# Smaller gathered-row token set (48 instead of 64), block-contiguous score scratch with new element indices, and rms scaling moved from queries to scores

A Trainium2 kernel in Tile, reviewed for correctness before it was run.

## The reference

~~~python
import math
import jax, jax.numpy as jnp
from jax import lax
import numpy as np
D_MODEL = 2048
BATCH = 1
SEQ = 256
DEPTH = 1
POOL_WINDOWS = (2, 4, 8, 16)
N_POOL_GROUPS = len(POOL_WINDOWS)
POOL_WIDTH = D_MODEL // 2
POOL_GROUP_WIDTH = POOL_WIDTH // N_POOL_GROUPS
POOL_OUT_GROUP = D_MODEL // N_POOL_GROUPS
GMLP_HEADS = 8
GMLP_HEAD_DIM = 128
GMLP_WIDTH = GMLP_HEADS * GMLP_HEAD_DIM
CHUNK = 128
IN_WIDTH = POOL_WIDTH + 2 * GMLP_WIDTH + 2 * D_MODEL
PEER_HEADS = 8
N_KEYS = 128
N_EXPERTS = N_KEYS * N_KEYS
QUERY_DIM = 256
HALF_DIM = QUERY_DIM // 2
TOPK = 16
TOKEN_BLOCK = 128
EPS = 1e-6
kernel_name = "hybrid_pool_sgu_peer_block"
def rms_norm(x, g):
    xf = x.astype(jnp.float32)
    y = xf * lax.rsqrt(jnp.mean(xf * xf, axis=-1, keepdims=True) + EPS)
    return (y * g.astype(jnp.float32)).astype(x.dtype)
def layer_norm(x, g, b):
    xf = x.astype(jnp.float32)
    mu = jnp.mean(xf, axis=-1, keepdims=True)
    var = jnp.mean(jnp.square(xf - mu), axis=-1, keepdims=True)
    y = (xf - mu) * lax.rsqrt(var + EPS)
    return (y * g.astype(jnp.float32) + b.astype(jnp.float32)).astype(x.dtype)
def pool_mixer(a, pool_scale, w_pool):
    B, S, _ = a.shape
    af = a.astype(jnp.float32)
    csum = jnp.cumsum(af, axis=1)
    pos1 = jnp.arange(1, S + 1, dtype=jnp.float32)
    groups = []
    for gi, w in enumerate(POOL_WINDOWS):
        sl = slice(gi * POOL_GROUP_WIDTH, (gi + 1) * POOL_GROUP_WIDTH)
        cg = csum[..., sl]
        prev = jnp.pad(cg, ((0, 0), (w, 0), (0, 0)))[:, :S]
        cnt = jnp.minimum(pos1, float(w))[None, :, None]
        groups.append((cg - prev) / cnt - af[..., sl])
    pooled = jnp.concatenate(groups, axis=-1) * pool_scale.astype(jnp.float32)
    pooled = pooled.astype(a.dtype).reshape(B, S, N_POOL_GROUPS, POOL_GROUP_WIDTH)
    y = jnp.einsum('bsgc,gcd->bsgd', pooled, w_pool)
    return y.reshape(B, S, D_MODEL)
def sgu_mixer(u, v, ln_v_g, ln_v_b, w_s, b_s, w_gproj):
    B, S, _ = u.shape
    u = jax.nn.gelu(u)
    v = layer_norm(jax.nn.gelu(v), ln_v_g, ln_v_b)
    nc = S // CHUNK
    v = v.reshape(B, nc, CHUNK, GMLP_HEADS, GMLP_HEAD_DIM)
    mask = jnp.tril(jnp.ones((CHUNK, CHUNK), dtype=w_s.dtype))
    sv = jnp.einsum('hts,bnshd->bnthd', w_s * mask[None], v)
    sv = sv + jnp.transpose(b_s)[None, None, :, :, None]
    y = u.reshape(B, nc, CHUNK, GMLP_HEADS, GMLP_HEAD_DIM) * sv
    return y.reshape(B, S, GMLP_WIDTH) @ w_gproj
def peer_ffn(h, w_q, sub_keys, expert_u, expert_v):
    B, S, D = h.shape
    q = (h @ w_q).astype(jnp.float32).reshape(B, S, PEER_HEADS, 2, HALF_DIM)
    kf = sub_keys.astype(jnp.float32)
    s1 = jnp.einsum('bshk,hnk->bshn', q[..., 0, :], kf[:, 0])
    s2 = jnp.einsum('bshk,hnk->bshn', q[..., 1, :], kf[:, 1])
    t1, i1 = lax.top_k(s1, TOPK)
    t2, i2 = lax.top_k(s2, TOPK)
    cand = (t1[..., :, None] + t2[..., None, :]).reshape(B, S, PEER_HEADS, TOPK * TOPK)
    cand_idx = (i1[..., :, None] * N_KEYS + i2[..., None, :]).reshape(B, S, PEER_HEADS, TOPK * TOPK)
    ts, ti = lax.top_k(cand, TOPK)
    idx = jnp.take_along_axis(cand_idx, ti, axis=-1)
    gate = jax.nn.softmax(ts, axis=-1)
    T = B * S
    E = PEER_HEADS * TOPK
    nb = T // TOKEN_BLOCK
    xb = h.reshape(nb, TOKEN_BLOCK, D)
    ib = idx.reshape(nb, TOKEN_BLOCK, E)
    gb = gate.reshape(nb, TOKEN_BLOCK, E).astype(h.dtype)
    def block(args):
        xt, it, gt = args
        ue = expert_u[it]
        ve = expert_v[it]
        act = jax.nn.gelu(jnp.einsum('td,ted->te', xt, ue))
        return jnp.einsum('te,ted->td', gt * act, ve)
    y = lax.map(block, (xb, ib, gb))
    return y.reshape(B, S, D)
def setup_inputs(seed: int = 0) -> dict:
    key = jax.random.key(seed)
    ks = jax.random.split(key, 20)
    f32 = jnp.float32
    nrm = lambda k, shape, s: jax.random.normal(k, shape, f32) * s
    x = nrm(ks[0], (BATCH, SEQ, D_MODEL), 1.0)
    norm1_g = 1.0 + nrm(ks[1], (D_MODEL,), 0.02)
    w_in = nrm(ks[2], (D_MODEL, IN_WIDTH), D_MODEL ** -0.5)
    b_gate = nrm(ks[3], (2 * D_MODEL,), 0.02)
    pool_scale = 1.0 + nrm(ks[4], (POOL_WIDTH,), 0.02)
    w_pool = nrm(ks[5], (N_POOL_GROUPS, POOL_GROUP_WIDTH, POOL_OUT_GROUP), POOL_GROUP_WIDTH ** -0.5)
    ln_v_g = 1.0 + nrm(ks[6], (GMLP_WIDTH,), 0.02)
    ln_v_b = nrm(ks[7], (GMLP_WIDTH,), 0.02)
    w_s = nrm(ks[8], (GMLP_HEADS, CHUNK, CHUNK), 0.5 * CHUNK ** -0.5)
    b_s = 1.0 + nrm(ks[9], (GMLP_HEADS, CHUNK), 0.02)
    w_gproj = nrm(ks[10], (GMLP_WIDTH, D_MODEL), GMLP_WIDTH ** -0.5)
    w_out = nrm(ks[11], (D_MODEL, D_MODEL), D_MODEL ** -0.5)
    norm2_g = 1.0 + nrm(ks[12], (D_MODEL,), 0.02)
    w_q = nrm(ks[13], (D_MODEL, PEER_HEADS * QUERY_DIM), D_MODEL ** -0.5)
    sub_keys = nrm(ks[14], (PEER_HEADS, 2, N_KEYS, HALF_DIM), HALF_DIM ** -0.5)
    expert_u = nrm(ks[15], (N_EXPERTS, D_MODEL), D_MODEL ** -0.5)
    expert_v = nrm(ks[16], (N_EXPERTS, D_MODEL), PEER_HEADS ** -0.5)
    final_g = 1.0 + nrm(ks[17], (D_MODEL,), 0.02)
    return {"x": x, "norm1_g": norm1_g, "w_in": w_in, "b_gate": b_gate,
            "pool_scale": pool_scale, "w_pool": w_pool, "ln_v_g": ln_v_g, "ln_v_b": ln_v_b,
            "w_s": w_s, "b_s": b_s, "w_gproj": w_gproj, "w_out": w_out,
            "norm2_g": norm2_g, "w_q": w_q, "sub_keys": sub_keys,
            "expert_u": expert_u, "expert_v": expert_v, "final_g": final_g}
def reference(x, norm1_g, w_in, b_gate, pool_scale, w_pool, ln_v_g, ln_v_b,
              w_s, b_s, w_gproj, w_out, norm2_g, w_q, sub_keys,
              expert_u, expert_v, final_g):
    P, G, D = POOL_WIDTH, GMLP_WIDTH, D_MODEL
    for _ in range(DEPTH):
        h = rms_norm(x, norm1_g)
        z = h @ w_in
        y_pool = pool_mixer(z[..., :P], pool_scale, w_pool)
        y_sgu = sgu_mixer(z[..., P:P + G], z[..., P + G:P + 2 * G],
                          ln_v_g, ln_v_b, w_s, b_s, w_gproj)
        gates = jax.nn.sigmoid(z[..., P + 2 * G:] + b_gate)
        merged = gates[..., :D] * y_pool + gates[..., D:] * y_sgu
        x = x + merged @ w_out
        x = x + peer_ffn(rms_norm(x, norm2_g), w_q, sub_keys, expert_u, expert_v)
    return rms_norm(x, final_g)
_first_inputs = setup_inputs
def setup_inputs(seed=0):
    import zlib
    import numpy as np
    out = dict(_first_inputs(seed))
    spreads = {}
    factors = {'norm1_g': 2.721,
     'b_gate': 4.872,
     'pool_scale': 14.565,
     'ln_v_g': 50.315,
     'ln_v_b': 52.376,
     'b_s': 18.639,
     'final_g': 7.998,
     'norm2_g': 8.0,
     'expert_u': 2.784}
    for name, (base, spread) in spreads.items():
        noise = np.random.default_rng([zlib.crc32(name.encode()), seed]).standard_normal(out[name].shape)
        drawn = base * np.exp(spread * noise) if base else spread * noise
        out[name] = __import__('jax').numpy.asarray(drawn.astype(out[name].dtype))
    for name, factor in factors.items():
        out[name] = (out[name] * factor).astype(out[name].dtype)
    return out
_drawn_inputs = setup_inputs
def setup_inputs(seed=0):
    import zlib
    import numpy as np
    out = dict(_drawn_inputs(seed))
    spreads = {}
    factors = {'pool_scale': 15.25,
     'ln_v_g': 16.133,
     'ln_v_b': 16.115,
     'b_s': 15.205,
     'final_g': 8.002,
     'norm2_g': 8.0}
    for name, (base, spread) in spreads.items():
        noise = np.random.default_rng([zlib.crc32(name.encode()), seed]).standard_normal(out[name].shape)
        drawn = base * np.exp(spread * noise) if base else spread * noise
        out[name] = __import__('jax').numpy.asarray(drawn.astype(out[name].dtype))
    for name, factor in factors.items():
        out[name] = (out[name] * factor).astype(out[name].dtype)
    return out
~~~

## The kernel before

This version passed the check below.

~~~python
from contextlib import ExitStack
import concourse.bass as bass
import concourse.tile as tile
from concourse import mybir
from concourse.masks import make_identity
from concourse._compat import with_exitstack
F32 = mybir.dt.float32
F32R = mybir.dt.float32r
F16 = mybir.dt.float16
U32 = mybir.dt.uint32
AF = mybir.ActivationFunctionType
ALU = mybir.AluOpType
AX = mybir.AxisListType
PSUM = bass.MemoryType.PSUM
P = 128
D = 2048
KC = D // P
T = 256
TB = T // P
NH = 8
TOPK = 16
NK = 128
EPS = 1e-6
WINDOWS = (2, 4, 8, 16)
NEG = -3.0e38
GP = 1024
HG = 512
RAW_BUFS = 6
BUFS = 5
AHEAD = 4
WARM = 10
GT = 16
NG = 64
ND = T - NG
REP = P // GT
GQ = 32
NQ = P // GQ
ROWS = 5
PACE = 4.5
FIRST_PACE = 6
LAST_PACE = 3
LEAD = 3
KB = 4
HELD = 2
SHARE = (2, 3)
USHARE = (0, 1)
TK_CREDIT = 0.95
V_CREDIT = 1.5
CREDIT = 0.5
class Stream:
    def __init__(self, nc, raw, hi, lo):
        self.nc = nc
        self.pools = (raw, hi, lo)
        self.src = []
        self.raw = {}
        self.parts = {}
        self.ld = self.sp = self.at = 0
        self.ahead = AHEAD
        self.share = (0, 1)
        self.before = {}
    def add(self, ap):
        self.src.append(ap)
    def load(self):
        i = self.ld
        if i in self.before:
            self.before.pop(i)()
        t = self.pools[0].tile([P, GP], F32, name="raw")
        src = self.src[i]
        if i == 0:
            for f in range(2):
                self.nc.sync.dma_start(t[:, f * HG:(f + 1) * HG], src[:, f * HG:(f + 1) * HG])
        else:
            self.nc.sync.dma_start(t, src)
        self.raw[i] = t
        self.ld += 1
    def split(self):
        i, f = divmod(self.sp, 2)
        if self.ld <= i:
            self.load()
        t = self.raw[i][:, f * HG:(f + 1) * HG]
        if f:
            self.raw.pop(i)
        h = self.pools[1].tile([P, HG], F32R, name="hi")
        l = self.pools[2].tile([P, HG], F32R, name="lo")
        self.nc.scalar.copy(h, t)
        eng = self.nc.gpsimd if self.sp % self.share[1] < self.share[0] else self.nc.vector
        eng.tensor_sub(l, t, h.bitcast(F32))
        self.parts[self.sp] = (h, l)
        self.sp += 1
    def next(self):
        n = len(self.src)
        while self.sp < min(2 * n, self.at + 1 + self.ahead):
            self.split()
        while self.ld < min(n, (self.sp + 1) // 2 + RAW_BUFS - 1):
            self.load()
        r = self.parts.pop(self.at)
        self.at += 1
        return r
@with_exitstack
def block_kernel(ctx: ExitStack, tc: tile.TileContext,
                 xT, norm1, w_v, w_in, b_gate, pool_scale, w_pool, ln_g, ln_b, w_sT, b_s,
                 w_gproj, w_out, norm2, w_q, keysT, exp_u, exp_rows, exp_v, final_g, out):
    nc = tc.nc
    V = nc.vector
    S = nc.scalar
    ctx.enter_context(tc.manual_schedule())
    def pool(stack, name, bufs=1, **kw):
        return stack.enter_context(tc.tile_pool(name=name, bufs=bufs, reuse_waits="tile", **kw))
    s_dram = nc.dram_tensor("s_scratch", (NK * P, ND), F32, kind="Internal").ap()
    const = pool(ctx, "const")
    hp = pool(ctx, "hp")
    rawp = pool(ctx, "rawp", RAW_BUFS)
    hip = pool(ctx, "hip", BUFS)
    lop = pool(ctx, "lop", BUFS)
    ps_stack = ExitStack()
    psA = pool(ps_stack, "psA", 6, space=PSUM)
    psY = pool(ps_stack, "psY", 2, space=PSUM)
    st = Stream(nc, rawp, hip, lop)
    for nb in range(2):
        for kq in range(8):
            st.add(w_v[nb, kq])
    for n in range(16):
        for half in range(2):
            st.add(w_in[n, half])
    for m in range(16):
        for half in range(2):
            st.add(w_in[16 + m, half])
        for half in range(2):
            st.add(w_in[32 + m, half])
        if m % 4 == 0:
            st.add(w_pool[m // 4])
        st.add(w_gproj[m])
    for w in (w_out, w_q):
        for m in range(16):
            for half in range(2):
                st.add(w[m, half])
    for i in range(NK):
        for half in range(2):
            st.add(exp_u[i, half])
    def bank():
        return psA.tile([P, 512], F32, name="acc")
    epst = const.tile([P, 1], F32, name="epst")
    V.memset(epst, EPS)
    warm = const.tile([P, 1], F32, name="warm")
    S.activation(warm, epst, AF.Gelu_apprx_tanh)
    with tc.tile_pool(name="wz", bufs=1, side="right") as wzp:
        wz = wzp.tile([P, 512], F16, name="wz")
        V.memset(wz, 0.0)
        wp = bank()
        for _ in range(WARM):
            nc.tensor.matmul(wp, wz[:, 0:P], wz, start=True, stop=True)
    hhl = hp.tile([P, KC, 2, T], F32R, name="hhl")
    hhi, hlo = hhl[:, :, 0], hhl[:, :, 1]
    xt = hp.tile([P, KC, T], F32, name="xt")
    iota = const.tile([P, NK], F16, name="iota")
    nc.gpsimd.iota(iota, pattern=[[1, NK]], base=0, channel_multiplier=0,
                   allow_small_or_imprecise_dtypes=True)
    rstd2 = const.tile([P, T], F32, name="rstd2")
    side = []
    late = []
    timed = []
    credit = [0.0]
    jobs = []
    fetched = []
    clock = [0, False, FIRST_PACE]
    def step():
        if fetched:
            job, r = fetched.pop(0)
            job[1](r)
        while jobs and len(fetched) < ROWS - 1:
            job = jobs.pop(0)
            fetched.append((job, job[0]()))
    def tick():
        if clock[1]:
            clock[0] += 1
            if clock[0] >= clock[2]:
                clock[0] -= clock[2]
                step()
    def work(us=CREDIT):
        for item in list(late):
            item[0] -= 1
            if item[0] <= 0:
                late.remove(item)
                item[1]()
        for item in list(timed):
            item[0] -= 1
            if item[0] <= 0:
                try:
                    item[0] = next(item[1])
                except StopIteration:
                    timed.remove(item)
        tick()
        credit[0] += us
        while side and credit[0] > 0:
            try:
                credit[0] -= next(side[0])
            except StopIteration:
                side.pop(0)
        if not side:
            credit[0] = min(credit[0], 0.0)
    def later(fn, n=1):
        late.append([n, fn])
    def drain():
        while side or late or timed:
            work(10.0)
    def split(src, m, hi, lo, scale=None):
        if scale is None:
            S.copy(hi[:, m], src)
            V.tensor_sub(lo[:, m], src, hi[:, m].bitcast(F32))
        else:
            S.activation(hi[:, m], src, AF.Copy, scale=scale)
            V.scalar_tensor_tensor(lo[:, m], src, scale, hi[:, m].bitcast(F32),
                                   op0=ALU.mult, op1=ALU.subtract)
    def mm3(ps, whi, wlo, ahi, alo, first, last):
        nc.tensor.matmul(ps, whi, ahi, start=first, stop=False)
        nc.tensor.matmul(ps, whi, alo, start=False, stop=False)
        nc.tensor.matmul(ps, wlo, ahi, start=False, stop=last)
    def mm3a(ps, ahi, alo, whi, wlo, first, last):
        nc.tensor.matmul(ps, ahi, whi, start=first, stop=False)
        nc.tensor.matmul(ps, ahi, wlo, start=False, stop=False)
        nc.tensor.matmul(ps, alo, whi, start=False, stop=last)
    def mm2(ps, whi, wlo, act, first, last):
        both = act.rearrange("p f t -> p (f t)")
        if last:
            nc.tensor.matmul(ps[:, :T], wlo, act[:, 0], start=False, stop=False)
        nc.tensor.matmul(ps, whi, both, start=first, stop=last)
        if not last:
            nc.tensor.matmul(ps[:, :T], wlo, act[:, 0], start=False, stop=False)
    def run_b(ps, act, blocks, us=CREDIT, whole=False):
        for k0 in range(0, blocks, 4):
            whi, wlo = st.next()
            for b in range(4):
                k = k0 + b
                w = slice(b * P, (b + 1) * P)
                if whole:
                    mm3(ps[:, :T], whi[:, w], wlo[:, w], act[:, k, 0], act[:, k, 1], k == 0, k == blocks - 1)
                else:
                    mm2(ps, whi[:, w], wlo[:, w], act[:, k], k == 0, k == blocks - 1)
            work(us)
    def joined(pool, ps):
        t = pool.tile([P, T], F32, name="join")
        S.copy(t, ps[:, T:])
        V.tensor_add(t, t, ps[:, :T])
        return t
    mix_stack = ExitStack()
    mix = pool(mix_stack, "mix")
    one1 = mix.tile([1, 2], F32, name="one1")
    nc.gpsimd.memset(one1, 1.0)
    ones = mix.tile([P, P], F32, name="ones")
    nc.gpsimd.memset(ones, 1.0 / D)
    vecs = mix.tile([P, 16 + 16 + 32 + 8], F32, name="vecs")
    g1, g2, bg, psc = vecs[:, 0:16], vecs[:, 16:32], vecs[:, 32:64], vecs[:, 64:72]
    nc.sync.dma_start(g1, norm1)
    def load_x(c):
        nc.sync.dma_start(xt[:, 2 * c:2 * c + 2], xT[:, 2 * c:2 * c + 2])
    for c in range(8):
        st.before[c] = lambda c=c: load_x(c)
    rstd = mix.tile([P, T], F32, name="rstd")
    yhl = mix.tile([P, 8, 2, T], F32R, name="yhl")
    phl = mix.tile([P, 8, 2, T], F32R, name="phl")
    def mean_square(acc, dst):
        ms = bank()
        nc.tensor.matmul(ms[:, :T], ones, acc, start=True, stop=True)
        S.activation(dst, ms[:, :T], AF.Sqrt, bias=epst)
        V.reciprocal(dst, dst)
    sgu_stack = ExitStack()
    sgu = pool(sgu_stack, "sgu")
    sgt = pool(sgu_stack, "sgt", 2)
    vln = sgu.tile([P, TB, 1024], F32, name="vln")
    lngb = sgu.tile([P, 2, 1024], F32, name="lngb")
    wsT = sgu.tile([P, NH, P], F32, name="wsT")
    bsr = sgu.tile([P, NH, P], F32, name="bsr")
    inv = sgu.tile([P, 4, TOPK], F32, name="inv")
    accq = sgu.tile([P, T], F32, name="accq")
    rs = sgu.tile([P, TB], F32, name="rs")
    def squares(k):
        if k == 0:
            S.activation(accq, xt[:, k], AF.Square)
        else:
            sq = sgt.tile([P, T], F32, name="sq")
            S.activation(sq, xt[:, k], AF.Square)
            V.tensor_add(accq, accq, sq)
    def setup():
        for dst, src in ((vecs[:, 16:32], norm2), (bg, b_gate), (psc, pool_scale),
                         (lngb[:, 0], ln_g.to_broadcast([P, 1024])),
                         (lngb[:, 1], ln_b.to_broadcast([P, 1024])), (wsT, w_sT),
                         (bsr, b_s.to_broadcast([P, 1024]).rearrange("p (h t) -> p h t", h=NH))):
            nc.sync.dma_start(dst, src)
        pos = sgt.tile([P, TOPK], F32, name="pos")
        nc.gpsimd.iota(pos, pattern=[[1, TOPK]], base=1, channel_multiplier=0,
                       allow_small_or_imprecise_dtypes=True)
        for g, w in enumerate(WINDOWS):
            V.tensor_scalar(inv[:, g], pos, float(w), None, op0=ALU.min)
        V.reciprocal(inv, inv)
        nc.gpsimd.affine_select(wsT, wsT, pattern=[[0, NH], [1, P]], compare_op=ALU.is_ge,
                                fill=0.0, base=0, channel_multiplier=-1)
    st.load()
    for m in range(2):
        split(xt[:, m], m, hhi, hlo, scale=g1[:, m:m + 1])
    vacc = []
    for nb in range(2):
        st.ahead = AHEAD if nb else 1
        acc = [bank() for _ in range(TB)]
        vacc.append(acc)
        for kq in range(8):
            for k in (2 * kq, 2 * kq + 1):
                whi, wlo = st.next()
                if nb == 0 and k + 2 < KC:
                    split(xt[:, k + 2], k + 2, hhi, hlo, scale=g1[:, k + 2:k + 3])
                for tb in range(TB):
                    ts = slice(tb * P, (tb + 1) * P)
                    mm3a(acc[tb], hhi[:, k, ts], hlo[:, k, ts], whi, wlo, k == 0, k == KC - 1)
            if nb == 0 and kq == 7:
                setup()
            if nb == 1:
                if kq < 4:
                    for k in range(4 * kq, 4 * kq + 4):
                        squares(k)
                elif kq == 5:
                    mean_square(accq, rstd)
                elif kq == 7:
                    pt = bank()
                    for tb in range(TB):
                        nc.tensor.matmul(pt[:, 2 * tb:2 * tb + 2], rstd[0:1, tb * P:(tb + 1) * P], one1,
                                         start=True, stop=True)
                    V.tensor_copy(rs, pt[:, 0:4:2])
    for nb in range(2):
        for tb in range(TB):
            S.activation(vln[:, tb, nb * 512:(nb + 1) * 512], vacc[nb][tb], AF.Gelu_apprx_tanh,
                         scale=rs[:, tb:tb + 1])
    def layer_norm():
        mvs, sds = [], []
        for tb in range(TB):
            stats = sgt.tile([P, 2, 6], F32, name="stats")
            for nb in range(2):
                V.bn_stats(stats[:, nb], vln[:, tb, nb * 512:(nb + 1) * 512])
                yield 0.6
            mv = sgt.tile([P, 2], F32, name="mv")
            V.bn_aggr(mv, stats)
            mvs.append(mv)
        for tb in range(TB):
            sd = sgt.tile([P, 1], F32, name="sd")
            S.activation(sd, mvs[tb][:, 1:2], AF.Sqrt, bias=epst)
            sds.append(sd)
        yield 0.3
        for tb in range(TB):
            V.reciprocal(sds[tb], sds[tb])
            V.tensor_scalar(vln[:, tb], vln[:, tb], mvs[tb][:, 0:1], sds[tb], op0=ALU.subtract, op1=ALU.mult)
            yield 0.8
            for f in range(2):
                s = slice(f * 512, (f + 1) * 512)
                V.tensor_mul(vln[:, tb, s], vln[:, tb, s], lngb[:, 0, s])
                yield 0.6
                V.tensor_add(vln[:, tb, s], vln[:, tb, s], lngb[:, 1, s])
                yield 0.6
    side.append(layer_norm())
    for c in range(8):
        ps = bank()
        run_b(ps, hhl, KC, 0.3, whole=True)
        z = sgt.tile([P, 16 + T], F32, name="z")
        nc.gpsimd.memset(z[:, 0:16], 0.0)
        V.tensor_mul(z[:, 16:], ps[:, :T], rstd)
        g = c // 2
        cur, w = z, 1
        while w < WINDOWS[g]:
            nxt = sgt.tile([P, 16 + T], F32, name=f"zw{w}")
            f = 2 * w - 1
            nc.gpsimd.tensor_add(nxt[:, f:], cur[:, f:], cur[:, f - w:16 + T - w])
            cur, w = nxt, 2 * w
        def pooled(c=c, g=g, w=w, cur=cur, z=z):
            pl = sgt.tile([P, T], F32, name="pl")
            V.scalar_tensor_tensor(pl, cur[:, 16:], 1.0 / w, z[:, 16:], op0=ALU.mult, op1=ALU.subtract)
            V.tensor_mul(pl[:, 0:16], cur[:, 16:32], inv[:, g])
            V.tensor_sub(pl[:, 0:16], pl[:, 0:16], z[:, 16:32])
            split(pl, c, phl[:, :, 0], phl[:, :, 1], scale=psc[:, c:c + 1])
        later(pooled, 4)
    while side:
        work(10.0)
    for c in range(8):
        ps = bank()
        run_b(ps, hhl, KC)
        pv = bank()
        for tb in range(TB):
            nc.tensor.matmul(pv[:, tb * P:(tb + 1) * P], vln[:, tb, c * P:(c + 1) * P],
                             wsT[:, c], start=True, stop=True)
        u = sgt.tile([P, T], F32, name="u")
        V.tensor_mul(u, joined(sgt, ps), rstd)
        S.activation(u, u, AF.Gelu_apprx_tanh)
        sv = sgt.tile([P, T], F32, name="sv")
        V.tensor_add(sv.rearrange("p (b t) -> p b t", b=TB),
                     pv[:, :T].rearrange("p (b t) -> p b t", b=TB),
                     bsr[:, c, None, :].to_broadcast([P, TB, P]))
        def gated(c=c, u=u, sv=sv):
            V.tensor_mul(sv, sv, u)
            split(sv, c, yhl[:, :, 0], yhl[:, :, 1])
        later(gated)
    drain()
    sgu_stack.close()
    mrg_stack = ExitStack()
    mrg = pool(mrg_stack, "mrg")
    mrt = pool(mrg_stack, "mrt", 2)
    mhl = mrg.tile([P, KC, 2, T], F32R, name="mhl")
    yps = mrg.tile([P, 4, T], F32, name="yps")
    for m in range(KC):
        gates = []
        for j in range(2):
            ps = bank()
            run_b(ps, hhl, KC)
            gt = mrt.tile([P, T], F32, name=f"gate{j}")
            V.tensor_mul(gt, joined(mrt, ps), rstd)
            S.activation(gt, gt, AF.Sigmoid, bias=bg[:, 16 * j + m:16 * j + m + 1])
            gates.append(gt)
        if m % 4 == 0:
            for j in range(4):
                if j % 2 == 0:
                    whi, wlo = st.next()
                py = bank()
                for kb in range(2):
                    s = slice((2 * (j % 2) + kb) * P, (2 * (j % 2) + kb + 1) * P)
                    c = 2 * (m // 4) + kb
                    mm2(py, whi[:, s], wlo[:, s], phl[:, c], kb == 0, kb == 1)
                S.copy(yps[:, j], py[:, T:])
                V.tensor_add(yps[:, j], yps[:, j], py[:, :T])
        ps = bank()
        run_b(ps, yhl, 8)
        V.tensor_mul(gates[0], gates[0], yps[:, m % 4])
        V.tensor_mul(gates[1], gates[1], joined(mrt, ps))
        V.tensor_add(gates[0], gates[0], gates[1])
        split(gates[0], m, mhl[:, :, 0], mhl[:, :, 1])
    accq = mrg.tile([P, T], F32, name="accq2")
    for m in range(KC):
        ps = bank()
        run_b(ps, mhl, KC)
        V.tensor_add(xt[:, m], xt[:, m], ps[:, :T])
        V.tensor_add(xt[:, m], xt[:, m], ps[:, T:])
        split(xt[:, m], m, hhi, hlo, scale=g2[:, m:m + 1])
        if m == 0:
            S.activation(accq, xt[:, m], AF.Square)
        else:
            sq = mrt.tile([P, T], F32, name="sq2")
            S.activation(sq, xt[:, m], AF.Square)
            V.tensor_add(accq, accq, sq)
    gs = pool(ctx, "gs", side="right")
    idxU = gs.tile([P, NG // GT, P // REP], U32, name="idxU")
    idxV = gs.tile([P, T], U32, name="idxV")
    idxS = gs.tile([P, ND], U32, name="idxS")
    gT = gs.tile([P, T], F32, name="gT")
    tpos = gs.tile([P, ND], F32, name="tpos")
    ident = gs.tile([P, P], F32, name="ident")
    fold = gs.tile([P, GT], F32, name="fold")
    rank = gs.tile([P, REP], F32, name="rank")
    quad = gs.tile([P, NQ, GQ], F32, name="quad")
    fg = gs.tile([P, 512], F32, name="fg")
    make_identity(nc, ident)
    nc.gpsimd.iota(tpos, pattern=[[1, ND]], base=0, channel_multiplier=0, allow_small_or_imprecise_dtypes=True)
    V.tensor_reduce(fold, ident.rearrange("p (r t) -> p t r", r=REP), axis=AX.X, op=ALU.add)
    V.tensor_reduce(rank, ident.rearrange("p (r t) -> p r t", r=REP), axis=AX.X, op=ALU.add)
    V.tensor_reduce(quad[:, 0], ident.rearrange("p (q t) -> p t q", q=NQ), axis=AX.X, op=ALU.add)
    for q in range(1, NQ):
        V.tensor_copy(quad[:, q], quad[:, 0])
    for q in range(NQ):
        nc.gpsimd.dma_start(fg[q * GQ:(q + 1) * GQ], final_g[:, q * 512:(q + 1) * 512].to_broadcast([GQ, 512]))
    ps = bank()
    run_b(ps, hhl, KC, whole=True)
    mean_square(accq, rstd2)
    mrg_stack.close()
    mix_stack.close()
    rp = pool(ctx, "rp", ROWS, side="right")
    hn = pool(ctx, "hn", side="right")
    yp = pool(ctx, "yp", 2, side="right")
    evp = pool(ctx, "evp", 2, side="right")
    act = [hn.tile([P, P // REP], F32, name=f"act{g}") for g in range(NG // GT)]
    h2n = {}
    identr = hn.tile([P, P], F32R, name="identr")
    V.tensor_copy(identr, ident)
    cb = hn.tile([P, REP, P // REP], F32, name="cb")
    tk_stack = ExitStack()
    tk = pool(tk_stack, "tk")
    tkt = pool(tk_stack, "tkt", 2)
    keys = tk.tile([P, 16, NK], F32, name="keys")
    nc.gpsimd.dma_start(keys, keysT)
    cv = tk.tile([P, TB, NH, TOPK], F32, name="cv")
    idf = tk.tile([P, TB, NH, TOPK], F32, name="idf")
    wide = tk.tile([P, NG // GT, REP, GT], F32, name="wide")
    for g in range(NG // GT):
        V.tensor_copy(wide[:, g], ident[:, None, P - NG + g * GT:P - NG + (g + 1) * GT].to_broadcast([P, REP, GT]))
    io16 = tk.tile([P, TOPK], F32, name="io16")
    V.tensor_copy(io16, iota[:, 0:TOPK])
    def top16(jobs, width, cost):
        for src, val, idx in jobs:
            V.max(val[:, 0:8], src)
        yield cost * len(jobs)
        for src, val, idx in jobs:
            V.max_index(idx[:, 0:8], val[:, 0:8], src)
        yield cost * len(jobs)
        reps = []
        for src, val, idx in jobs:
            rep = tkt.tile([P, width], F32, name=f"rep{width}", bufs=len(jobs))
            V.match_replace(rep, val[:, 0:8], src, NEG)
            reps.append(rep)
        yield cost * len(jobs)
        for (src, val, idx), rep in zip(jobs, reps):
            V.max(val[:, 8:16], rep)
        yield cost * len(jobs)
        for (src, val, idx), rep in zip(jobs, reps):
            V.max_index(idx[:, 8:16], val[:, 8:16], rep)
        yield cost * len(jobs)
    def topk_head(h, tb, sc):
        tv = tkt.tile([P, 2, TOPK], F32, name="tv")
        tix = tkt.tile([P, 2, TOPK], U32, name="tix")
        yield from top16([(sc[half][tb], tv[:, half], tix[:, half]) for half in range(2)], NK, 0.21)
        cand = tkt.tile([P, TOPK, TOPK], F32, name="cand", bufs=1)
        V.tensor_add(cand, tv[:, 0, :, None].to_broadcast([P, TOPK, TOPK]),
                     tv[:, 1, None, :].to_broadcast([P, TOPK, TOPK]))
        yield 0.35
        cix = tkt.tile([P, TOPK], U32, name="cix", bufs=1)
        yield from top16([(cand.rearrange("p a b -> p (a b)"), cv[:, tb, h], cix)], 256, 0.34)
        tif = tkt.tile([P, 2, TOPK], F32, name="tif", bufs=1)
        ab = tkt.tile([P, 2, TOPK], U32, name="ab", bufs=1)
        abf = tkt.tile([P, 2, TOPK], F32, name="abf", bufs=1)
        V.tensor_copy(tif, tix)
        V.tensor_scalar(ab[:, 0], cix, 4, None, op0=ALU.logical_shift_right)
        V.tensor_scalar(ab[:, 1], cix, 15, None, op0=ALU.bitwise_and)
        V.tensor_copy(abf, ab)
        yield 0.5
        oh = tkt.tile([P, 2, TOPK, TOPK], F32, name="oh", bufs=1)
        V.tensor_tensor(oh, abf[:, :, :, None].to_broadcast([P, 2, TOPK, TOPK]),
                        io16[:, None, None, :].to_broadcast([P, 2, TOPK, TOPK]), op=ALU.is_equal)
        yield 0.6
        V.tensor_mul(oh, oh, tif[:, :, None, :].to_broadcast([P, 2, TOPK, TOPK]))
        yield 0.6
        sel = tkt.tile([P, 2, TOPK], F32, name="sel", bufs=1)
        V.tensor_reduce(sel, oh, axis=AX.X, op=ALU.add)
        V.scalar_tensor_tensor(idf[:, tb, h], sel[:, 0], float(NK), sel[:, 1], op0=ALU.mult, op1=ALU.add)
        yield 0.8
    def finish_topk(tb):
        ex = tk.tile([P, NH, TOPK], F32, name="ex")
        V.tensor_sub(ex, cv[:, tb], cv[:, tb, :, 0:1].to_broadcast([P, NH, TOPK]))
        S.activation(ex, ex, AF.Exp)
        yield 0.2
        sm = tk.tile([P, NH], F32, name="sm")
        V.tensor_reduce(sm, ex, axis=AX.X, op=ALU.add)
        V.reciprocal(sm, sm)
        V.tensor_mul(ex, ex, sm[:, :, None].to_broadcast([P, NH, TOPK]))
        yield 0.6
        ids = idf[:, tb].rearrange("p h k -> p (h k)")
        ts = slice(tb * P, (tb + 1) * P)
        nd = min(ND, (tb + 1) * P) - tb * P
        if tb == TB - 1:
            pt = bank()
            for g in range(NG // GT):
                nc.tensor.matmul(pt[:, g * P:(g + 1) * P], wide[:, g].rearrange("p r t -> p (r t)"), ids,
                                 start=True, stop=True)
            yield 0.3
            own = tkt.tile([P, 2 * TOPK * TOPK], F32, name="oh", bufs=1)
            own = own[:, 0:NG * REP].rearrange("p (g n r) -> p g n r", g=NG // GT, r=REP)
            V.tensor_mul(own, pt[:, 0:(NG // GT) * P].rearrange("p (g r n) -> p g n r", g=NG // GT, r=REP),
                         rank[:, None, None, :].to_broadcast([P, NG // GT, P // REP, REP]))
            sel = tk.tile([P, NG // GT, P // REP], F32, name="sel")
            V.tensor_reduce(sel, own, axis=AX.X, op=ALU.add)
            V.tensor_copy(idxU, sel)
            yield 0.4
        pt = bank()
        nc.tensor.transpose(pt[:, 0:P], ids, ident)
        nc.tensor.transpose(pt[:, P:2 * P], ex.rearrange("p h k -> p (h k)"), ident)
        yield 0.1
        S.copy(gT[:, ts], pt[:, P:2 * P])
        V.tensor_copy(idxV[:, ts], pt[:, 0:P])
        V.scalar_tensor_tensor(idxS[:, tb * P:tb * P + nd], pt[:, 0:nd], float(ND), tpos[:, tb * P:tb * P + nd],
                               op0=ALU.mult, op1=ALU.add)
        yield 0.6
        if tb == TB - 1:
            st.share = USHARE
            clock[1] = True
    yb = {}
    def fetch(src, idx):
        r = rp.tile([P, D], F32, name="rows")
        nc.gpsimd.indirect_dma_start(out=r, out_offset=None, in_=src,
                                     in_offset=bass.IndirectOffsetOnAxis(ap=idx, axis=0))
        return r
    def coefs(src, t0):
        x = yp.tile([P, GT], F32, name="cx")
        cd = yp.tile([P, GT * GQ], F32, name="cd")
        V.memset(cd, 0.0)
        V.tensor_mul(x, src, rstd2[:, t0:t0 + GT])
        S.activation(x, x, AF.Gelu_apprx_tanh)
        V.tensor_mul(cd[:, 0::GQ + 1], x, gT[:, t0:t0 + GT])
        yb[t0] = [cd, None]
    def fold_coefs(g):
        V.tensor_mul(cb, act[g][:, None, :].to_broadcast([P, REP, P // REP]),
                     rank[:, :, None].to_broadcast([P, REP, P // REP]))
        pt = bank()
        def product():
            nc.tensor.matmul(pt[:, 0:GT], cb.rearrange("p r n -> p (r n)"), fold, start=True, stop=True)
            later(lambda: coefs(pt[:, 0:GT], ND + g * GT))
        later(product, 8)
    def u_job(g, n):
        def consume(r):
            V.scalar_tensor_tensor(r, r, 1.0, h2n[g], op0=ALU.mult, op1=ALU.mult, accum_out=act[g][:, n:n + 1])
            if n == P // REP - 1:
                if g == 0:
                    clock[2] = PACE
                if g + HELD < NG // GT:
                    timed.append([1, token_rows([g + HELD])])
                later(lambda: fold_coefs(g))
        return lambda: fetch(exp_rows, idxU[:, g, n:n + 1]), consume
    def v_job(t):
        t0, m = t - t % GT, t % GT
        def consume(r):
            if m == 0:
                yb[t0][1] = psY.tile([P, 512], F32, name="y")
            cd, y = yb[t0]
            for q in range(NQ):
                nc.tensor.matmul(y[q * GQ:(q + 1) * GQ], cd[:, m * GQ:(m + 1) * GQ], r[:, q * 512:(q + 1) * 512],
                                 start=(m == 0), stop=(m == GT - 1))
            if m == 0:
                for c in range(4):
                    for q in range(NQ):
                        nc.tensor.matmul(y[q * GQ:q * GQ + GT, c * P:(c + 1) * P], xt[:, 4 * q + c, t0:t0 + GT],
                                         ident, start=False, stop=False)
            if m == GT - 1:
                later(lambda: square(y, t0))
        return lambda: fetch(exp_v, idxV[:, t:t + 1]), consume
    def square(y, t0):
        sq = yp.tile([P, 512], F32, name="sq")
        ssq = yp.tile([P, 2], F32, name="ssq")
        V.memset(ssq, 0.0)
        S.activation(sq, y, AF.Square, accum_out=ssq[:, 0:1])
        def total():
            ms = bank()
            nc.tensor.matmul(ms[:, 0:2], quad.rearrange("p q t -> p (q t)"), ssq, start=True, stop=True)
            later(lambda: scale(ms))
        def scale(ms):
            rt = yp.tile([P, 1], F32, name="rt")
            S.activation(rt, ms[:, 0:1], AF.Sqrt, bias=epst, scale=1.0 / D)
            V.reciprocal(rt, rt)
            z = yp.tile([P, 512], F32, name="sq")
            V.scalar_tensor_tensor(z, y, rt, fg, op0=ALU.mult, op1=ALU.mult)
            for q in range(NQ):
                nc.sync.dma_start(out[t0:t0 + GT, q * 512:(q + 1) * 512], z[q * GQ:q * GQ + GT])
        later(total)
    rows_u = [u_job(g, n) for g in range(NG // GT) for n in range(P // REP)]
    rows_v = [v_job(t) for t in range(ND, T)]
    first = P // REP + LEAD
    jobs.extend(rows_u[:first])
    for n in range(NG):
        jobs.append(rows_v[n])
        jobs.extend(rows_u[first + n + n // 8:first + n + 1 + (n + 1) // 8])
    def token_rows(groups):
        for g in groups:
            gt = slice(ND + g * GT, ND + (g + 1) * GT)
            h2n[g] = hn.tile([P, D], F32, name="h2n", bufs=HELD)
            for q4 in range(4):
                pt = bank()
                for k in range(4 * q4, 4 * q4 + 4):
                    for f in range(2):
                        nc.tensor.matmul(pt[0:GT, (k % 4) * P:(k % 4 + 1) * P], hhl[:, k, f, gt], identr,
                                         start=(f == 0), stop=(f == 1))
                later(lambda g=g, q4=q4, pt=pt: S.copy(h2n[g][0:GT, q4 * 512:(q4 + 1) * 512], pt[0:GT]))
                yield 3
            def copies(g=g):
                for r in range(1, REP):
                    nc.sync.dma_start(h2n[g][r * GT:(r + 1) * GT], h2n[g][0:GT])
            later(copies, 2)
    sc_keep = {}
    second = []
    def scores(n, qt):
        sp = bank()
        for tb in range(TB):
            nc.tensor.matmul(sp[:, tb * P:(tb + 1) * P], qt[:, tb * P:(tb + 1) * P], keys[:, n],
                             start=True, stop=True)
        sc = [tkt.tile([P, NK], F32, name=f"sc{tb}", bufs=16 if tb == 0 else 8) for tb in range(TB)]
        for tb in range(TB):
            S.copy(sc[tb], sp[:, tb * P:(tb + 1) * P])
        sc_keep[n] = sc
        if n % 2:
            pair = [sc_keep.pop(n - 1), sc_keep.pop(n)]
            side.append(topk_head(n // 2, 1, pair))
            second.append(topk_head(n // 2, 0, pair))
    def query(ps):
        qt = tkt.tile([P, T], F32, name="qt")
        V.tensor_mul(qt, ps[:, :T], rstd2)
        return qt
    qt = query(ps)
    st.share = SHARE
    timed.append([24, token_rows(range(HELD))])
    for n in range(1, 16):
        ps = bank()
        run_b(ps, hhl, KC, TK_CREDIT, whole=True)
        scores(n - 1, qt)
        qt = query(ps)
    def run_u(ps):
        o2 = ps[:, 0:2 * ND].rearrange("p (f t) -> p f t", f=2)
        o1 = ps[:, 0:ND]
        for k0 in range(0, KC, 4):
            whi, wlo = st.next()
            for k in range(k0, k0 + 4):
                w = slice((k - k0) * P, (k - k0 + 1) * P)
                if k < KC - 1:
                    nc.tensor.matmul(o2, whi[:, w], hhl[:, k, :, 0:ND], start=(k == 0), stop=False)
                    nc.tensor.matmul(o1, wlo[:, w], hhl[:, k, 0, 0:ND], start=False, stop=False)
                else:
                    nc.tensor.matmul(o1, wlo[:, w], hhl[:, k, 0, 0:ND], start=False, stop=False)
                    nc.tensor.matmul(o2, whi[:, w], hhl[:, k, :, 0:ND], start=False, stop=True)
            work(TK_CREDIT)
    keep = {}
    def evac(i, ps):
        t = evp.tile([P, ND], F32, name="ev")
        if i % KB == 0:
            keep[0] = evp.tile([P, KB, ND], F32, name="es")
        es = keep[0]
        def join():
            V.tensor_add(es[:, i % KB], ps[:, 0:ND], t)
            if i % KB == KB - 1:
                later(store, 6 if i < NK - 1 else 1)
        def store():
            nc.sync.dma_start(s_dram[(i + 1 - KB) * P:(i + 1) * P].rearrange("(k j) t -> j k t", j=P), es)
        S.copy(t, ps[:, ND:2 * ND])
        later(join)
    for i in range(NK):
        if i == NK - 2:
            clock[2] = LAST_PACE
        ps = bank()
        run_u(ps)
        if i == 0:
            scores(15, qt)
            side.append(finish_topk(1))
        later(lambda i=i, ps=ps: evac(i, ps))
    clock[1] = False
    drain()
    flat = s_dram.rearrange("e (t o) -> (e t) o", o=1)
    order = [t for tb in (1, 0) for t in range(tb * P, min(ND, (tb + 1) * P))]
    elems = [(t - t % GT, t % GT) for t in order]
    se = {}
    def element():
        t0, m = elems.pop(0)
        while side and t0 < P:
            work(V_CREDIT)
        if m == 0:
            se[t0] = yp.tile([P, GT], F32, name="se")
        nc.gpsimd.indirect_dma_start(out=se[t0][:, m:m + 1], out_offset=None, in_=flat,
                                     in_offset=bass.IndirectOffsetOnAxis(ap=idxS[:, t0 + m:t0 + m + 1], axis=0))
        if m == GT - 1:
            coefs(se[t0], t0)
    def with_elements(job, n):
        def go():
            r = job[0]()
            for _ in range(min(n, len(elems))):
                element()
            return r
        return go, job[1]
    rest = list(jobs)
    jobs.clear()
    for _ in range(0 if rest else GT):
        element()
    left = GT
    for k, job in enumerate(rest):
        n = -(-left // (len(rest) - k)) if k >= 2 * len(rest) - GT else 1
        n = min(n, left)
        jobs.append(with_elements(job, n))
        left -= n
    for t in order:
        jobs.append(with_elements(v_job(t), 1))
    side.extend(second)
    side.append(finish_topk(0))
    while fetched or jobs:
        step()
        work(V_CREDIT)
    drain()
    tk_stack.close()
    ps_stack.close()
def _layout(inp):
    import numpy as np
    def c(a):
        return np.ascontiguousarray(a)
    def cols(w, nk):
        k, n = w.shape
        return c(w.reshape(k // (nk * P), nk, P, n // P, P).transpose(3, 0, 2, 1, 4)
                 .reshape(n // P, k // (nk * P), P, nk * P))
    def vec(a):
        return c(a.reshape(-1, P).T)
    a = {k: np.asarray(v) for k, v in inp.items()}
    w_in = a["w_in"]
    wb = np.concatenate([w_in[:, 0:2048], w_in[:, 3072:7168]], axis=1)
    wv = w_in[:, 2048:3072].reshape(8, 2, P, 2, 512).transpose(3, 0, 2, 1, 4).reshape(2, 8, P, GP)
    return [
        ("xT", c(a["x"][0].T.reshape(KC, P, T).transpose(1, 0, 2))),
        ("norm1", vec(a["norm1_g"])),
        ("w_v", c(wv)),
        ("w_in", cols(wb, 8)),
        ("b_gate", vec(a["b_gate"])),
        ("pool_scale", vec(a["pool_scale"])),
        ("w_pool", c(a["w_pool"].reshape(4, 2, P, 4, P).transpose(0, 2, 3, 1, 4).reshape(4, P, GP))),
        ("ln_g", c(a["ln_v_g"].reshape(1, 1024))),
        ("ln_b", c(a["ln_v_b"].reshape(1, 1024))),
        ("w_sT", c(a["w_s"].transpose(2, 0, 1))),
        ("b_s", c(a["b_s"].reshape(1, 1024))),
        ("w_gproj", cols(a["w_gproj"], 8)[:, 0]),
        ("w_out", cols(a["w_out"], 8)),
        ("norm2", vec(a["norm2_g"])),
        ("w_q", cols(a["w_q"], 8)),
        ("keysT", c(a["sub_keys"].reshape(16, NK, P).transpose(2, 0, 1))),
        ("exp_u", c(a["expert_u"].reshape(NK, P, 2, 8, P).transpose(0, 2, 4, 3, 1).reshape(NK, 2, P, GP))),
        ("exp_rows", c(a["expert_u"])),
        ("exp_v", c(a["expert_v"])),
        ("final_g", c(a["final_g"].reshape(1, D))),
    ]
def kernel(**inputs):
    import numpy as _np
    import concourse.bacc as _bacc
    from concourse.bass_utils import run_bass_kernel_spmd as _run
    nc = _bacc.Bacc("TRN2", target_bir_lowering=False, num_devices=1)
    arrays, args = {}, []
    for name, a in _layout(inputs):
        a = _np.ascontiguousarray(a)
        arrays["in_" + name] = a
        args.append(nc.dram_tensor("in_" + name, a.shape, mybir.dt.from_np(a.dtype), kind="ExternalInput").ap())
    args.append(nc.dram_tensor("out_y", (T, D), F32, kind="ExternalOutput").ap())
    with tile.TileContext(nc) as tc:
        block_kernel(tc, *args)
    r = _run(nc, [arrays], core_ids=[0])
    return r.results[0]["out_y"].reshape(1, T, D)
~~~

## The change

The change rebalances the PEER stage by sending 208 tokens through the dense expert product and 48 through row gathers, with the paces of the row jobs retuned to match. The dense score scratch in DRAM is re-laid so that each four-block store writes one contiguous 3328-byte run per partition, and the element indices are rebuilt from the expert number's bit fields. The second norm's reciprocal is applied per token while the key scores are evacuated, which frees VectorE from the query scaling. The replication of gathered-token activations is spread over several work slots, and element gathers are kept to the last sixteen leftover row jobs.

~~~diff
--- before.py
+++ after.py
@@ -29,17 +29,17 @@
 BUFS = 5
 AHEAD = 4
 WARM = 10
 GT = 16
-NG = 64
+NG = 48
 ND = T - NG
 REP = P // GT
 GQ = 32
 NQ = P // GQ
 ROWS = 5
-PACE = 4.5
+PACE = 5.75
 FIRST_PACE = 6
-LAST_PACE = 3
+LAST_PACE = 2.5
 LEAD = 3
 KB = 4
 HELD = 2
 SHARE = (2, 3)
@@ -105,9 +105,9 @@
     S = nc.scalar
     ctx.enter_context(tc.manual_schedule())
     def pool(stack, name, bufs=1, **kw):
         return stack.enter_context(tc.tile_pool(name=name, bufs=bufs, reuse_waits="tile", **kw))
-    s_dram = nc.dram_tensor("s_scratch", (NK * P, ND), F32, kind="Internal").ap()
+    s_dram = nc.dram_tensor("s_scratch", (NK // KB * P, KB * ND), F32, kind="Internal").ap()
     const = pool(ctx, "const")
     hp = pool(ctx, "hp")
     rawp = pool(ctx, "rawp", RAW_BUFS)
     hip = pool(ctx, "hip", BUFS)
@@ -444,8 +444,9 @@
     idxU = gs.tile([P, NG // GT, P // REP], U32, name="idxU")
     idxV = gs.tile([P, T], U32, name="idxV")
     idxS = gs.tile([P, ND], U32, name="idxS")
     gT = gs.tile([P, T], F32, name="gT")
+    rs2 = gs.tile([P, TB], F32, name="rs2")
     tpos = gs.tile([P, ND], F32, name="tpos")
     ident = gs.tile([P, P], F32, name="ident")
     fold = gs.tile([P, GT], F32, name="fold")
     rank = gs.tile([P, REP], F32, name="rank")
@@ -462,8 +463,12 @@
         nc.gpsimd.dma_start(fg[q * GQ:(q + 1) * GQ], final_g[:, q * 512:(q + 1) * 512].to_broadcast([GQ, 512]))
     ps = bank()
     run_b(ps, hhl, KC, whole=True)
     mean_square(accq, rstd2)
+    pt = bank()
+    for tb in range(TB):
+        nc.tensor.matmul(pt[:, 2 * tb:2 * tb + 2], rstd2[0:1, tb * P:(tb + 1) * P], one1, start=True, stop=True)
+    V.tensor_copy(rs2, pt[:, 0:4:2])
     mrg_stack.close()
     mix_stack.close()
     rp = pool(ctx, "rp", ROWS, side="right")
     hn = pool(ctx, "hn", side="right")
@@ -546,8 +551,9 @@
         ids = idf[:, tb].rearrange("p h k -> p (h k)")
         ts = slice(tb * P, (tb + 1) * P)
         nd = min(ND, (tb + 1) * P) - tb * P
         if tb == TB - 1:
+            yield 3.0
             pt = bank()
             for g in range(NG // GT):
                 nc.tensor.matmul(pt[:, g * P:(g + 1) * P], wide[:, g].rearrange("p r t -> p (r t)"), ids,
                                  start=True, stop=True)
@@ -565,9 +571,19 @@
         nc.tensor.transpose(pt[:, P:2 * P], ex.rearrange("p h k -> p (h k)"), ident)
         yield 0.1
         S.copy(gT[:, ts], pt[:, P:2 * P])
         V.tensor_copy(idxV[:, ts], pt[:, 0:P])
-        V.scalar_tensor_tensor(idxS[:, tb * P:tb * P + nd], pt[:, 0:nd], float(ND), tpos[:, tb * P:tb * P + nd],
+        at = tkt.tile([P, 2 * TOPK * TOPK], F32, name="oh", bufs=1)
+        at = at[:, 0:3 * P].rearrange("p (c t) -> p c t", c=3)
+        for c, (shift, mask) in enumerate(((9, NK - 1), (7, KB - 1), (0, NK - 1))):
+            part = tk.tile([P, P], U32, name="part")
+            V.tensor_scalar(part, idxV[:, ts], shift, mask, op0=ALU.logical_shift_right, op1=ALU.bitwise_and)
+            V.tensor_copy(at[:, c], part)
+        yield 1.0
+        V.scalar_tensor_tensor(at[:, 2], at[:, 0], float(P), at[:, 2], op0=ALU.mult, op1=ALU.add)
+        V.scalar_tensor_tensor(at[:, 1, 0:nd], at[:, 1, 0:nd], float(ND), tpos[:, tb * P:tb * P + nd],
+                               op0=ALU.mult, op1=ALU.add)
+        V.scalar_tensor_tensor(idxS[:, tb * P:tb * P + nd], at[:, 2, 0:nd], float(KB * ND), at[:, 1, 0:nd],
                                op0=ALU.mult, op1=ALU.add)
         yield 0.6
         if tb == TB - 1:
             st.share = USHARE
@@ -657,12 +673,13 @@
                         nc.tensor.matmul(pt[0:GT, (k % 4) * P:(k % 4 + 1) * P], hhl[:, k, f, gt], identr,
                                          start=(f == 0), stop=(f == 1))
                 later(lambda g=g, q4=q4, pt=pt: S.copy(h2n[g][0:GT, q4 * 512:(q4 + 1) * 512], pt[0:GT]))
                 yield 3
-            def copies(g=g):
-                for r in range(1, REP):
-                    nc.sync.dma_start(h2n[g][r * GT:(r + 1) * GT], h2n[g][0:GT])
-            later(copies, 2)
+            def replicate(r, g=g):
+                nc.sync.dma_start(h2n[g][r * GT:(r + 1) * GT], h2n[g][0:GT])
+                if r < REP - 1:
+                    later(lambda: replicate(r + 1), 3 if g >= HELD else 1)
+            later(lambda: replicate(1), 2)
     sc_keep = {}
     second = []
     def scores(n, qt):
         sp = bank()
@@ -670,17 +687,17 @@
             nc.tensor.matmul(sp[:, tb * P:(tb + 1) * P], qt[:, tb * P:(tb + 1) * P], keys[:, n],
                              start=True, stop=True)
         sc = [tkt.tile([P, NK], F32, name=f"sc{tb}", bufs=16 if tb == 0 else 8) for tb in range(TB)]
         for tb in range(TB):
-            S.copy(sc[tb], sp[:, tb * P:(tb + 1) * P])
+            S.activation(sc[tb], sp[:, tb * P:(tb + 1) * P], AF.Copy, scale=rs2[:, tb:tb + 1])
         sc_keep[n] = sc
         if n % 2:
             pair = [sc_keep.pop(n - 1), sc_keep.pop(n)]
             side.append(topk_head(n // 2, 1, pair))
             second.append(topk_head(n // 2, 0, pair))
     def query(ps):
         qt = tkt.tile([P, T], F32, name="qt")
-        V.tensor_mul(qt, ps[:, :T], rstd2)
+        S.copy(qt, ps[:, :T])
         return qt
     qt = query(ps)
     st.share = SHARE
     timed.append([24, token_rows(range(HELD))])
@@ -713,13 +730,13 @@
             V.tensor_add(es[:, i % KB], ps[:, 0:ND], t)
             if i % KB == KB - 1:
                 later(store, 6 if i < NK - 1 else 1)
         def store():
-            nc.sync.dma_start(s_dram[(i + 1 - KB) * P:(i + 1) * P].rearrange("(k j) t -> j k t", j=P), es)
+            nc.sync.dma_start(s_dram[i // KB * P:(i // KB + 1) * P], es.rearrange("j k t -> j (k t)"))
         S.copy(t, ps[:, ND:2 * ND])
         later(join)
     for i in range(NK):
-        if i == NK - 2:
+        if i == NK - 3:
             clock[2] = LAST_PACE
         ps = bank()
         run_u(ps)
         if i == 0:
@@ -754,8 +771,11 @@
     for _ in range(0 if rest else GT):
         element()
     left = GT
     for k, job in enumerate(rest):
+        if k < len(rest) - GT:
+            jobs.append(job)
+            continue
         n = -(-left // (len(rest) - k)) if k >= 2 * len(rest) - GT else 1
         n = min(n, left)
         jobs.append(with_elements(job, n))
         left -= n
~~~

## The check

The check is the build for the chip, then a run in the instruction-level simulator with its race detector on. The run must end, and the outputs must be finite and agree with the reference within bounds. The ways it can end:

A. it passes
B. a data race: two accesses to the same memory (SBUF, PSUM or DRAM) that nothing orders, a PSUM bank conflict among them
C. a semaphore race: a wait that different increments can meet, or an increment or clear that is not ordered with a wait and can change what the wait sees
D. deadlock or hang: instructions wait on each other for ever, whether the build finds the cycle, the simulator stops, or the run times out
E. NaN or inf turns up in an output or on the way
F. wrong values: finite, but they differ from the reference by more than the check allows
G. a read of memory that was never written or still holds another tile's data, or an access out of bounds
H. the build refuses the kernel: no space, an operand or instruction that the hardware rules do not allow, or a check of the builder such as low-precision accumulation
I. the chip stops the program with an error

## The review, before the run

**Scratch layout against indices (riskiest for values).** The store writes `s_dram[i // KB * P:(i // KB + 1) * P]` from `es.rearrange("j k t -> j (k t)")`. Expert e = 128·i + j at token t therefore sits at ((e>>9)·128 + (e&127))·832 + ((e>>7)&3)·208 + t.
- The loop extracts (9,127), (7,3) and (0,127). It then forms `at[:, 0]*P + at[:, 2]`, `at[:, 1]*ND + tpos`, and the first times `KB * ND` plus the second, which matches.
- The maximum is 4096·832 − 1 = 3,407,871, below 2^24, so fp32 is exact and the gather stays in bounds.
- `nd` is 128 for tb 0 and 80 for tb 1. `tpos` and `idxS` have 208 columns.

**Tiles in `finish_topk`.** `at` uses 384 of the 512 columns of tag "oh" (bufs=1). `own` is finished before it, and the generators in `side` run one at a time. `part` (bufs=1) is written and read on VectorE alone, in order.

**NG = 48.**
- `2*ND` = 416 columns fit one PSUM bank.
- `wide` starts at token 80 of block 1, which is token 208.
- `own` has 48·8 = 384 columns, equal to 3·128 in `pt`.
- 208 is a multiple of 16, so groups stay aligned.

**Job order at trace time.** A late `coefs` would raise a missing `yb` key.
- List indices: u(0,15) is 15 and v0 is 19. u(1,15) is 43 and v16 is 53. u(2,15) is 73 and v32 is 80.
- The fold chain needs about 10 calls of `work`; four steps at 5.75 give 23.
- The clock starts about 18 works into 512. Some 87 of the 96 jobs are then consumed during the stream, so u(2,15) is well before the `drain()`.
- About five jobs remain in `rest`. Their element counts are 4, 3, 3, 3, 3, a total of 16. The new `continue` matters only above 16 leftovers and still leaves 16 single elements.

**`replicate` closure.** `lambda: replicate(1)` looks the name up late, and the generator rebinds it for the next group. The rebind comes 12 works later, while the group-0 chain ends after 8. For group 2 the chain takes about 33 works and nothing rebinds the name. u(2,0) is 30 steps away, so every partition of `h2n[2]` is written first. Its slot came from `h2n[0]`, whose last reader u(0,15) triggers the refill.

**Slots.**
- `cd` (2): group 2 is made near index 75, after v15 at 50. The first tail group is made when v47 is fetched, after v31 was consumed.
- `psY` (2): each `y` is released three works after its last row, and its slot is reused a group later.
- `rows`: four fetched against five slots.
- `es` (2): stored six works after its last join, well before reuse.

**`rs2`.** It repeats the earlier `rs` construction. `one1` is still alive because `mix_stack.close()` follows. Scores have tokens on partitions, so `scale=rs2[:, tb:tb+1]` scales the right rows. A positive per-token factor commutes with the key product apart from rounding, and `split` already uses `AF.Copy` with a per-partition scale.

**Ordering on DRAM.** All stores are traced before the element gathers, the last one flushed by `drain()`. The gathers still read the whole scratch through `flat`. Row ranges of the stores are disjoint.

**Operands.** Both operations of the new `tensor_scalar` are bit operations on U32 with integer immediates, the same kind as the existing `ab` lines.

**SBUF space (least trust).**
- The left side in the top-k phase is 95,552 base + 13,088 `tk` + 20,544 `tkt` = 129,184 bytes per partition.
- The right side is 7,104 + 40,960 + 17,600 + 8,576 + 8,320 = 82,560.
- The total is 211,744. The Trainium skill's SBUF page gives about 208 KiB usable, or 212,992. The margin is about 1.2 KB, and the earlier version used about 600 bytes less.

The score rounding could swap near-tied experts, but it is of the same size as the rounding already present.

Chances: A 88, B 2, C 1, D 2, E 1, F 2, G 1, H 3, I 0.

Forecast: A.

## The result

The version passed the check. It also gave the right result on a Trainium2 chip.

## Which parts matter

Each of these was run through the same check:

- the change without its part at lines 466 to 550 (from `mrg_stack.close()`) of the kernel before: was refused by the build ("  line 834, in kernel: with tile.TileContext(nc) as tc:")
- the change without its part at lines 569 to 664 (from `V.scalar_tensor_tensor(idxS[:, tb * P:tb * P + nd], pt[:, 0:nd], float`) of the kernel before: gave wrong values ("output 0 (1, 256, 2048): relative error 2.287e-01 (under 2e-2 is asked for); farthest at (0, 4, 659): -20.16044044494629 for -154.05593872070312")
- the change without its part at lines 717 to 758 (from `nc.sync.dma_start(s_dram[(i + 1 - KB) * P:(i + 1) * P].rearrange("(k j`) of the kernel before: was refused by the build ("AssertionError: in_.size() = 106496, out.size() = 425984 in_.shape = (128, 4, 208), out.shape = (128, 4, 832) /   line 741, in block_kernel: run_u(ps) /   line 722, in run_u: work(TK_CREDIT)")

## Why

**Scratch layout and indices.** The store writes `s_dram[i // KB * P:(i // KB + 1) * P]` from `es.rearrange("j k t -> j (k t)")`. Expert e = 128·i + j at token t therefore sits at ((e>>9)·128 + (e&127))·832 + ((e>>7)&3)·208 + t. The loop over `((9, NK - 1), (7, KB - 1), (0, NK - 1))` and the three `scalar_tensor_tensor` lines build that same number. Its largest value is 3,407,871, below 2^24, so fp32 holds it exactly and the gather stays inside the scratch.

The runs with a part left out decide this place.
- Without the part that holds the new index code, the old formula e·208 + t meets the new layout. For e = 1 it gives 208 + t, which is now the score of expert 128. The index stays in bounds, so no access fails, and only the values show it: "relative error 2.287e-01", farthest at token 4. Token 4 is below 208, so its coefficients come through `idxS`. That part also holds `replicate`, but the old `copies` writes the same bytes, and only for the gathered tokens from 208 on.
- Without the part that holds the new store, the build refuses. `es` has 128·4·208 = 106,496 elements, and the old row range of the new scratch has 512·832 = 425,984. These are the two sizes in the assertion. The other lines of that part, `NK - 3` and the `continue`, are not isolated.

**Order of stores and gathers.** Stores go out on `nc.sync` and element gathers on `nc.gpsimd`. The last store is traced by the `drain()` that precedes `flat = s_dram.rearrange(...)`, so every store is traced before any `element()`. The passing run with the race detector agrees. A gather moved ahead of that `drain()` could read a block not yet stored (not run).

**The per-token scale.** `scores` reads `scale=rs2[:, tb:tb + 1]`. Its producer is the pair of matmuls from `rstd2[0:1, ...]` and `one1`, then `V.tensor_copy(rs2, pt[:, 0:4:2])`. They stand before `mix_stack.close()`, so `one1` is still alive. Scores have tokens on partitions, so the factor falls on the right rows, and it commutes with the key product up to rounding.

The run without the part that holds this producer was refused at `with tile.TileContext(nc) as tc:`. `rs2` would then be read and never written, and a tile gets its slot at its first write, so that is the likely reason. The quoted message gives only a line, and the same part also holds `yield 3.0`. The cause of that refusal is therefore not proved.

**Staggered replication.** `lambda: replicate(1)` finds its name late. For the first two groups the chain ends within about 8 calls of `work`, and group 1 rebinds the name 12 calls after group 0 bound it. Group 2 runs in a generator of its own and takes about 33 calls from the row that starts it, and nothing rebinds its name. Its first reader is 30 row steps away, and at 5.75 ticks a step that is well over 33. By the same count, a gap of 2 calls for group 0 would already have let its last `replicate(r + 1)` write into the next group's tile (not run).

**Slots and space.** `at` reuses the tag "oh" after `own` has had its last read, and the generators in `side` run one at a time. Counted by hand, SBUF needs 211,744 of about 212,992 bytes per partition. The passing build shows that it fits, not by how much.

**Not settled.** No run isolates the change of `NG`, the new paces, the move of the scale from queries to scores, or the new `continue`. For these there is only the pass as a whole and the reading above. Whether the version is faster is not shown.

## On a chip

The result states that this version also gave the right result on a Trainium2 chip, so the open question is closed for that run. Nothing shown covers other inputs, where the moved scaling could round two near-tied expert scores the other way, or the timing on the chip.

## The review in hindsight

The forecast was right. The deciding step was writing the store's address and the gather's address as formulas in e and t and finding them equal, with the maximum checked against 2^24. The run without the new index code confirms that this was a place where values could go wrong.

The least trust went to SBUF space, with a margin of about 1.2 KB. The build accepted the kernel, so that doubt is closed, although no tool message confirms the figure.

There are two real gaps. The review counted `psY`, `cd`, `rows` and `es`, but not the six banks of `psA`, although the change takes one more `bank()` just after `mean_square(accq, rstd2)`. There `ps` is still held until `query`, while the banks of `mean_square` and `rs2` are each read by the next instructions, so at most three are in use at that point. The review also said nothing of `yield 3.0`, which delays the index work of token block 1, and with it the start of the row jobs, in the credit accounting.

## What to carry to other kernels

When a scratch buffer is re-laid, write the producer's address and the consumer's address as formulas in the same variables and compare them, with the largest index checked for exactness in the dtype that computes it. Here a store whose element count no longer matched its destination was refused by the build, but a stale index formula that stays in bounds can run to the end and show only as wrong values, as it did here. When a scale moves to another operand, check that the new operand has a writer, traced before its first reader and before the pools it draws on are closed.
